# A change to a kernel

A Trainium2 kernel in Tile. Each change is traced through the code before it is run; then its result is given, and at the end why.

## The inputs

From the reference program:

~~~python
D_MODEL = 2048
BATCH = 1
SEQ = 256
DEPTH = 1
N_META = 16
D_MIX = 2 * D_MODEL
D_CONV = D_MIX // 2
CONV_GROUPS = 16
SHORT_CONV_W = 3
D_SSM = D_MIX - D_CONV
SSM_HEAD_DIM = 64
SSM_HEADS = D_SSM // SSM_HEAD_DIM
SSM_GROUPS = 8
SSM_HEADS_PER_GROUP = SSM_HEADS // SSM_GROUPS
SSM_STATE = 128
SSM_CONV_W = 4
CHUNK = 128
SSD_FRONT_PAD = CHUNK - N_META
D_XBC = D_SSM + 2 * SSM_GROUPS * SSM_STATE
D_IN_PROJ = 3 * D_CONV + D_SSM + D_XBC + SSM_HEADS
D_FF = 4 * D_MODEL
EPS = 1e-6
DT_MIN = 1e-3
DT_MAX = 1e-1
kernel_name = "hymba_shortconv_ssd_hybrid_layer"
_first_inputs = setup_inputs
_narrow_inputs = setup_inputs
~~~

## The kernel

This version passes the check below. Parts that the changes do not touch are left out, as marked.

~~~python
from contextlib import ExitStack, nullcontext
import numpy as np
import concourse.bass as bass
import concourse.tile as tile
from concourse import mybir
from concourse._compat import with_exitstack
F32 = mybir.dt.float32
F32R = mybir.dt.float32r
AF = mybir.ActivationFunctionType
ALU = mybir.AluOpType
AX = mybir.AxisListType
P = 128
D = 2048
SEQ = 256
META = 16
T = SEQ + META
KD = D // P
DFF = 4 * D
NFF = DFF // P
NCONV = 16
TAIL = 3
FL = {(1,0,2):(0,1),(1,1,0):(2,3)}
TCARGS = dict(schedule_with_timeline_sim=True)
NGRP = 8
EPS = 1e-6
O_B, O_C, O_V, O_Z, O_X = 0, 2048, 4096, 6144, 8192
O_SB, O_SC, O_DT = 10240, 11264, 12288
V_G0, V_GCN, V_GSN, V_SCW, V_CW, V_CB, V_DSK, V_DTB, V_AL, V_G2 = (
    0, 16, 32, 48, 96, 224, 256, 272, 273, 274)
NV = 290
C_ID, C_MASK, C_REP, C_SEL, C_M4, C_HOT, C_NS = (
    0, 128, 256, 384, 392, 396, 402)
NCST = 786
def bc(ap, axis, shape):
    return ap.unsqueeze(axis).broadcast_to(shape)
@with_exitstack
def hymba_layer(ctx: ExitStack, tc: tile.TileContext, ht, x, meta, vec, cst, g1, g3,
                w_in, w_out, w_ff1, w_ff2, out):
    nc = tc.nc
    PSUM = bass.MemoryType.PSUM
# ... lines 41 to 46 left out
    const = ctx.enter_context(tc.tile_pool(name="const", bufs=1))
    ring = ctx.enter_context(tc.tile_pool(name="ring", bufs=3))
    raws = ctx.enter_context(tc.tile_pool(name="raws", bufs=3, side="right"))
    yctx = ctx.enter_context(ExitStack())
    ybuf = yctx.enter_context(tc.tile_pool(name="ybuf", bufs=1, side="right"))
    nctx = ctx.enter_context(ExitStack())
    nrm = nctx.enter_context(tc.tile_pool(name="nrm", bufs=1, side="right"))
    pm = ctx.enter_context(tc.tile_pool(name="pm", bufs=4, space=PSUM))
    pa = ctx.enter_context(tc.tile_pool(name="pa", bufs=3, space=PSUM))
    pn = ctx.enter_context(tc.tile_pool(name="pn", bufs=1, space=PSUM))
    def banks(i):
        if i % 2 == 0:
            return [pm.tile([P, 512], F32, tag="mm", name="mm") for _ in range(4)]
        return ([pa.tile([P, 512], F32, tag="aux", name="mm") for _ in range(3)]
                + [pn.tile([P, 512], F32, tag="n", name="mm")])
    def auxbank():
        return pa.tile([P, 512], F32, tag="aux", name="aux")
    def rsqrt(r, v, t, u, meanwhile=None):
        act(t, v, AF.Sqrt)
        if meanwhile:
            meanwhile()
        else:
            ts(u, v, -0.5, None, op0=ALU.mult)
        nc.vector.reciprocal(r, t)
        mul(t, r, r)
        mul(t, t, u)
        stt(r, t, 1.5, r, op0=ALU.add, op1=ALU.mult)
    aux, clock = [], [0]
    def later(delay, fn):
        aux.append((clock[0] + delay, fn))
    def chain(steps):
        if steps:
            (delay, fn), rest = steps[0], steps[1:]
            def run():
                fn()
                chain(rest)
            later(delay, run)
    def pump():
        clock[0] += 1
        due = [a for a in aux if a[0] <= clock[0]]
        if due:
            first = min(due, key=lambda a: a[0])
            aux.remove(first)
            first[1]()
    def drain():
        while aux:
            pump()
    def kp(w, k0, nk, c0, n):
        return w[k0 * P:(k0 + nk) * P, c0:c0 + n].rearrange("(k p) n -> p k n", p=P)
# ... lines 96 to 99 left out
    pieces = []
# ... lines 101 to 110 left out
    base_out = len(pieces)
# ... lines 112 to 114 left out
    base_ff2 = len(pieces)
    pieces += [(2, [(0, 1024, kp(w_ff2, k, 2, 1024 * h, 1024))]) for h in range(2) for k in k_ff]
    parts = {}
    def fetch(i, which=("raw", "wh", "wl")):
        nk = pieces[i][0]
        got = []
        for t, d, n in (("raw", F32, 3), ("wh", F32R, 3), ("wl", F32R, 2)):
            if t not in which:
                continue
            if t == "raw":
                pool = raws
            elif i == base_ff1 - 1:
                pool, n = last, 1
            elif t == "wl" and i >= base_out + 2 and i % 3 == (1 if i < base_ff1 else 2):
                pool, n = wl3, 1
            else:
                pool = ring
            tile_ = pool.tile([P, 2048], d, tag=t, name=t, bufs=n)
            got.append(tile_.rearrange("p (k n) -> p k n", k=nk))
        return got
    def rows_in(i, raw, ks):
        for lo, hi, src in pieces[i][1]:
            nc.sync.dma_start(raw[:, ks, lo:hi], src[:, ks])
    def halve(raw, wh, wl, ks):
        nc.scalar.copy(wh[:, ks], raw[:, ks])
        nc.vector.tensor_sub(wl[:, ks], raw[:, ks], wh[:, ks])
    seven, sums = {}, {}
    def add_up(i):
        if i not in seven or i in sums:
            return
        raw = fetch(i, ("raw",))[0]
        rows_in(i, raw, slice(0, 2))
        t, th, tl = seven[i]()
        nc.vector.tensor_sub(t[:, 0:2], raw[:, :, 512:], raw[:, 0].rearrange("p (a n) -> p a n", a=2))
        nc.vector.tensor_sub(t[:, 2], raw[:, 1, 512:], t[:, 0])
        nc.vector.tensor_sub(t[:, 3], raw[:, 1, :512], t[:, 2])
        for half in (slice(0, 2), slice(2, 4)):
            nc.scalar.copy(th[:, half], t[:, half])
        nc.vector.tensor_sub(tl, t, th)
        sums[i] = (raw, th, tl)
    def load(i):
        if i >= len(pieces) or i in parts:
            return
        nk, ff1 = pieces[i][0], base_ff1 <= i < base_ff2
        if i in seven:
            add_up(i)
            raw, th, tl = sums[i]
            wh, wl = fetch(i, ("wh", "wl"))
            halve(raw, wh, wl, slice(1, 2))
            nc.scalar.copy(wh[:, 0, :512], raw[:, 0, :512])
            nc.vector.tensor_sub(wl[:, 0, :512], raw[:, 0, :512], wh[:, 0, :512])
            parts[i] = (wh, wl)
            return
        raw, wh, wl = fetch(i)
        rows_in(i, raw, slice(0, nk))
        for k in range(0, nk, 1 if ff1 else nk // 2):
            if ff1:
                g = vcol(V_G2 + (i - base_ff1) % 4 * 4 + k)
                act(wh[:, k], raw[:, k], AF.Copy, scale=g)
                stt(wl[:, k], raw[:, k], g, wh[:, k].bitcast(F32), op0=ALU.mult, op1=ALU.subtract)
            elif i < base_out + 2:
                halve(raw, wh, wl, slice(k, k + nk // 2))
            else:
                nc.scalar.copy(wh[:, k], raw[:, k])
        if not ff1 and i >= base_out + 2:
            nc.vector.tensor_sub(wl, raw, wh)
        parts[i] = (wh, wl)
    def piece(i):
        for d in range(3):
            load(i + d)
        return parts[i]
    vec_sb = const.tile([P, NV], F32, name="vec_sb")
    cst_sb = const.tile([P, NCST], F32, name="cst_sb")
    ident = cst_sb[:, C_ID:C_ID + P]
    ones = const.tile([P, P], F32, name="ones")
    nc.vector.memset(ones, 1.0)
    nsel = nrm.tile([P, 6, 64], F32R, name="nsel")
    hot = nrm.tile([P, 6, P], F32R, name="hot")
    rhl = nrm.tile([P, SEQ], F32R, name="rhl")
    def vcol(i):
        return vec_sb[:, i:i + 1]
    yt = [ybuf.tile([P, 2, SEQ], F32, tag=f"y{i}", name=f"y{i}") for i in range(16)]
    def scratch(tag, dtype=F32):
        t = nrm.tile([P, 2, SEQ], dtype, tag=tag, name=tag)
        return t.rearrange("p a b -> p (a b)")
    quarters = {}
    def sumsq(q, y2, rows):
        sq, sqh, sql = scratch("sq"), scratch("sqh", F32R), scratch("sql", F32R)
# ... lines 203 to 208 left out
        def products():
            if q not in quarters:
                quarters[q] = [pn.tile([P, 512], F32, tag="n", name="nps"), 0]
# ... lines 212 to 222 left out
    def norm_rows(q):
        ps = quarters[q][0]
        v = scratch("nv")[:64, :SEQ]
        rt = scratch("nr")[:64]
        r, t = rt[:, :SEQ], rt[:, SEQ:]
        ts(v, ps[:64, :SEQ], EPS, None, op0=ALU.add)
        rsqrt(r, v, t, v)
        nc.vector.tensor_copy(rhl[:64], r)
        nc.vector.tensor_sub(rhl[32:64], r[32:64], rhl[32:64])
    def norm_apply(q, i):
        rb = auxbank()
        if i < 2:
            y2, gcol, slots = yt[2 * q + i], V_GCN + 4 * q + 2 * i, (2 * i, 2 * i + 1)
        else:
            y2, gcol, slots = yt[8 + 2 * q + i - 2], V_GSN + 4 * q + 2 * (i - 2), (2 + i,)
        for n, slot in enumerate(slots):
            mm(rb[:, n * SEQ:(n + 1) * SEQ], lhsT=hot[:, slot], rhs=rhl, start=True, stop=True)
        for t in range(2):
            n = t if i < 2 else 0
            stt(y2[:, t], y2[:, t], vcol(gcol + t), rb[:, n * SEQ:(n + 1) * SEQ],
                op0=ALU.mult, op1=ALU.mult)
    with ExitStack() as p1:
        xxp = p1.enter_context(tc.tile_pool(name="xxp", bufs=1))
        xp = p1.enter_context(tc.tile_pool(name="xp", bufs=1, side="right"))
        sp = p1.enter_context(tc.tile_pool(name="sp", bufs=1))
        XX = [xxp.tile([P, 2, T], F32R, name=f"XX{k}") for k in range(KD)]
        XH, XL = ([x[:, i] for x in XX] for i in range(2))
        R0 = xp.tile([P, T], F32, name="R0")
        R0sq = xp.tile([P, T], F32, name="R0sq")
        dtt = xp.tile([P, 4, 32], F32, name="dtt")
        hlx = xp.tile([P, 2, P], F32, name="hlx")
        ah = xp.tile([P, 2, 4, P], F32R, name="ah")
        ecs = xp.tile([P, 2, 32], F32, name="ecs")
        carry = xp.tile([P, 32], F32, name="carry")
        xs0 = sp.tile([P, 2, T], F32, tag="xs", name="hs0", bufs=2)
        hs = [xs0[:, 0], xs0[:, 1]] + [yt[k].rearrange("p a b -> p (a b)")[:, :T] for k in range(2, KD)]
        wdt = sp.tile([P, 2, 256], F32, tag="xd", name="wdt").rearrange("p a b -> p (a b)")
        warm = xp.tile([P, 1], F32, name="warm")
        act(warm, ones[:, 0:1], AF.Square)
        nc.sync.dma_start(vec_sb[:, :V_GCN], vec[:, :V_GCN])
        rq = xp.tile([P, 3, 3], F32, name="rq")
        def split_input(k):
            if k % 4 == 0:
                first.append(fetch(k // 4))
                parts[k // 4] = first[-1][1:]
            one = slice(k % 4, k % 4 + 1)
            nc.sync.dma_start(hs[k], ht[k * P:(k + 1) * P, :])
            rows_in(k // 4, first[-1][0], one)
            halve(*first[-1], one)
            act(XH[k], hs[k], AF.Copy, scale=vcol(V_G0 + k))
            stt(XL[k], hs[k], vcol(V_G0 + k), XH[k].bitcast(F32), op0=ALU.mult, op1=ALU.subtract)
            if k == 8:
                nc.sync.dma_start(vec_sb[:, V_GCN:], vec[:, V_GCN:])
                nc.sync.dma_start(cst_sb, cst)
        first = []
        def norm_input(k):
            xg = sp.tile([P, T], F32, tag="acc", name="xg", bufs=3)
            stt(xg, hs[k], vcol(V_G0 + k), R0, op0=ALU.mult, op1=ALU.mult)
            nc.scalar.copy(XH[k], xg)
            nc.vector.tensor_sub(XL[k], xg, XH[k])
        def input_norms():
            v, r, t = rq[:, 0], rq[:, 1], rq[:, 2]
            nc.vector.memset(v, 0.0)
            for i, (src, n) in enumerate(((meta, META), (x[:P], P), (x[P:], P))):
                xn = raws.tile([P, 2048], F32, tag="raw", name="xn")[:n]
                nc.sync.dma_start(xn, src)
                act(xn, xn, AF.Square, accum_out=v[:n, i:i + 1])
            ts(v, v, 1.0 / D, EPS, op0=ALU.mult, op1=ALU.add)
            rsqrt(r, v, t, v)
            dg = sp.tile([P, T], F32, tag="th", name="dg", bufs=2)
            ps = auxbank()
            for i, (lo, n) in enumerate(((0, META), (META, P), (META + P, P))):
                ts(dg[:n, lo:lo + n], ident[:n, :n], r[:n, i:i + 1], None, op0=ALU.mult)
                mm(ps[:, lo:lo + n], lhsT=ones[:n], rhs=dg[:n, lo:lo + n], start=True, stop=True)
            nc.scalar.copy(R0, ps[:, :T])
            act(R0sq, R0, AF.Square)
        def small(tag, dtype=F32):
            if tag not in ("e", "d", "sts"):
                return scratch(tag, dtype)
            shape = [P, 2, 256] if tag == "sts" else [P, 4, P]
            t = sp.tile(shape, dtype, tag=tag, name="dt_" + tag, bufs=2 if tag == "d" else 1)
            return t.rearrange("p a b -> p (a b)")
        dts = {}
        def dt_proj():
# ... lines 307 to 321 left out
            dts["dv"] = dv
        def dt_softplus(step):
            if step == 0:
                dts.update(zip(("e", "s", "q", "p", "dt"),
# ... lines 326 to 343 left out
        def dt_decay():
# ... lines 345 to 349 left out
            an = sp.tile([32, 1], F32, tag="an", name="an")
# ... lines 351 to 359 left out
            dl = sp.tile([32, 32], F32, tag="dl", name="dl")
# ... lines 361 to 379 left out
        def dt_stack():
# ... lines 381 to 389 left out
            for c in range(2):
# ... lines 391 to 393 left out
                for lo, hi, src in ((0, 32, ahf), (32, 64, alo)):
                    mul(ah[lo:hi, c], bc(src[lo:hi, cs], 1, [32, 4, P]),
                                         bc(m4[lo:hi], 2, [32, 4, P]))
                for lo, hi in ((64, 96), (96, 128)):
                    nc.vector.tensor_copy(ah[lo:hi, c], bc(m4[lo:hi], 2, [32, 4, P]))
        def dt_consts():
            ts(vec_sb[:, V_CW:V_DSK], vec_sb[:, V_CW:V_DSK], 0.5, None, op0=ALU.mult)
            nc.vector.tensor_copy(nsel.rearrange("p i m -> p (i m)"), cst_sb[:, C_NS:C_NS + 384])
            for i in range(6):
                nc.vector.tensor_copy(hot[:, i], cst_sb[:, C_HOT + i:C_HOT + i + 1].broadcast_to([P, P]))
            nc.vector.memset(rhl.bitcast(F32), 0.0)
        pers = p1.enter_context(tc.tile_pool(name="pers", bufs=1))
        xem, bmt = [], []
        for i in range(2):
            a = pers.tile([P, 256], F32, name=f"xem{i}")
            b = pers.tile([P, P], F32, name=f"bmt{i}")
            nc.gpsimd.memset(a, 0.0)
            nc.gpsimd.memset(b, 0.0)
            xem.append(a)
            bmt.append(b)
        def conv4(ps, ft, width, off, dst):
            n = off + width
            raw = sp.tile([P, T], F32, tag="ev", name="ev", bufs=2)
            nc.scalar.copy(raw[:, :n], ps)
            acc = sp.tile([P, T], F32, tag="acc", name="acc", bufs=3)[:, :width]
            th = sp.tile([P, T], F32, tag="th", name="th", bufs=2)[:, :width]
# ... lines 420 to 428 left out
        def silu2(dst, z):
            th = sp.tile([P, T], F32, tag="th", name="th", bufs=2)
            act(th[:, :SEQ], z, AF.Tanh, scale=0.5)
            stt(dst, th[:, :SEQ], 1.0, z, op0=ALU.add, op1=ALU.mult)
        def first_gate(g, t):
            mul(sz[g][:, t], sz[g][:, t], R0[:, META:])
            silu2(sz[g][:, t], sz[g][:, t])
        def heads(ap):
            return ap.rearrange("p (h d) -> p h d", h=4)
        def ssd(g, xs, bf, cf):
            xe, bm = xem[g % 2], bmt[g % 2]
            sel = cst_sb[:, C_SEL + g:C_SEL + g + 1]
            xd = sp.tile([P, 2, 256], F32, tag="xd", name="xd")
            xe1 = sp.tile([P, 256], F32, tag="xe1", name="xe1")
            b1 = sp.tile([P, P], F32, tag="b1", name="b1")
            cb = sp.tile([P, 2, P], F32, tag="cb", name="cb")
            sts = sp.tile([P, 2, 256], F32, tag="sts", name="sts")
            yk = sp.tile([P, 2, 256], F32, tag="e", name="yk")
            ds = []
            got = {}
            def dts_of(i, n):
                return bc(dtt[:n, i, 4 * g:4 * g + 4], 2, [n, 4, 64])
            def flip_x():
                t1 = auxbank()
                for c in range(2):
                    for t in range(2):
                        tr(t1[:, (2 * c + t) * P:(2 * c + t + 1) * P],
                           xs[:, t, META + P * c:META + P * (c + 1)], ident)
                for c in range(2):
                    mul(heads(xd[:, c]), heads(t1[:, c * 256:(c + 1) * 256]), dts_of(c, P))
                mul(heads(xe1), heads(t1[:, 0:256]), dts_of(2, P))
            def flip_b():
                t2 = auxbank()
                for t in range(2):
                    tr(t2[:META, t * P:(t + 1) * P], xs[:, t, :META], ident)
                tr(t2[:META, 256:384], bf[:, :META], ident)
                tr(t2[:, 384:512], bf[:, META:META + P], ident)
                mul(heads(xe[:META]), heads(t2[:META, 0:256]), dts_of(3, META))
                nc.scalar.copy(bm[:META], t2[:META, 256:384])
                nc.scalar.copy(b1, t2[:, 384:512])
            def c_times_b():
                cbp = auxbank()
                for c in range(2):
                    mm(cbp[:, c * P:(c + 1) * P], lhsT=bf[:, META + P * c:META + P * (c + 1)],
                       rhs=cf[:, P * c:P * (c + 1)], start=True, stop=True)
                mul(cb, cbp[:, :256].rearrange("p (a b) -> p a b", a=2),
                    bc(cst_sb[:, C_MASK:C_MASK + P], 1, [P, 2, P]))
            def states():
                s_ = auxbank()
                mm(s_[:, 0:256], lhsT=bm, rhs=xe, start=True, stop=True)
                mm(s_[:, 256:512], lhsT=b1, rhs=xe1, start=True, stop=True)
                nc.scalar.copy(sts[:, 0], s_[:, 0:256])
                mul(heads(sts[:, 1]), heads(sts[:, 0]), bc(carry[:, 4 * g:4 * g + 4], 2, [P, 4, 64]))
                nc.vector.tensor_add(sts[:, 1], sts[:, 1], s_[:, 256:512])
            def within(c):
                def run():
                    lg = sp.tile([P, P], F32R, tag="lg", name="lg", bufs=2)
                    ts(lg, hlx[:, c], sel, None, op0=ALU.mult)
                    def products():
                        pd = auxbank()
                        mm(pd, lhsT=lg, rhs=ah[:, c].rearrange("p r l -> p (r l)"), start=True, stop=True)
                        d_ = sp.tile([P, 4, P], F32, tag="d", name="d_", bufs=2)
                        df = d_.rearrange("p r l -> p (r l)")
                        ts(df, pd, 0.0, None, op0=ALU.min)
                        act(df, df, AF.Exp)
                        ds.append(d_)
                        mul(d_, d_, bc(cb[:, c], 1, [P, 4, P]))
                    later(1, products)
                return run
            def from_start():
                po = auxbank()
                for c in range(2):
                    mm(po[:, 256 * c:256 * (c + 1)], lhsT=cf[:, P * c:P * (c + 1)], rhs=sts[:, c],
                       start=True, stop=True)
                for c in range(2):
                    mul(heads(yk[:, c]), heads(po[:, 256 * c:256 * (c + 1)]),
                        bc(ecs[:, c, 4 * g:4 * g + 4], 2, [P, 4, 64]))
            def outputs(c):
                if c == 0:
                    got["y"] = auxbank()
                for t in range(2):
                    for j in range(2):
                        r = 2 * t + j
                        mm(got["y"][64 * j:64 * (j + 1), t * 256 + c * P:t * 256 + (c + 1) * P],
                           lhsT=xd[:, c, r * 64:(r + 1) * 64], rhs=ds[c][:, r], start=True, stop=True)
            def flip_y():
                yo = auxbank()
                for c in range(2):
                    for t in range(2):
                        tr(yo[:, t * 256 + c * P:t * 256 + (c + 1) * P], yk[:, c, t * P:(t + 1) * P], ident)
                y2 = yt[8 + g]
                nc.vector.tensor_add(y2, y2, yo.rearrange("p (t l) -> p t l", t=2))
                stt(y2, sz.pop(g), 0.5, y2, op0=ALU.mult, op1=ALU.mult)
            def gate():
                y2 = yt[8 + g]
                for t in range(2):
                    stt(y2[:, t], xs[:, t, META:], vcol(V_DSK + 2 * g + t),
                        got["y"][:, t * SEQ:(t + 1) * SEQ], op0=ALU.mult, op1=ALU.add)
            def norm():
                sumsq(g // 2, yt[8 + g], (4 + g % 2,))
            chain([(5, flip_x), (1, flip_b), (1, c_times_b), (1, within(0)),
                   (1, states), (1, within(1)), (1, from_start), (1, lambda: outputs(0)), (1, lambda: outputs(1)),
                   (0, gate), (1, flip_y), (1, norm)])
        def product(o, wh, wl, k, f, kk, lo, both):
            fs = slice(f * P, (f + 1) * P)
            n, last = T - lo, kk == KD - 1
            if both:
                mm(o[:, :2 * n].rearrange("p (i t) -> p i t", i=2), lhsT=wh[:, k, fs], rhs=XX[kk][:, :, lo:],
                   start=(kk == 0), stop=False)
            else:
                mm(o[:, :n], lhsT=wh[:, k, fs], rhs=XH[kk][:, lo:], start=(kk == 0), stop=False)
                mm(o[:, :n], lhsT=wh[:, k, fs], rhs=XL[kk][:, lo:], start=False, stop=False)
            mm(o[:, :n], lhsT=wl[:, k, fs], rhs=XH[kk][:, lo:], start=False, stop=last)
        def whole(dst, ps):
            nc.scalar.copy(dst, ps[:, SEQ:])
            nc.vector.tensor_add(dst, dst, ps[:, :SEQ])
        t_lo = {"z": META, "b": META, "c": META - 2, "v": META - 2}
        for gi, (kind, idx) in enumerate(groups):
# ... lines 547 to 549 left out
            if kind == "s":
                xs = sp.tile([P, 2, T], F32, tag="xs", name="xs", bufs=2)
                bf = sp.tile([P, T], F32, tag="bf", name="bf", bufs=2)
                cf = sp.tile([P, SEQ], F32, tag="cf", name="cf", bufs=2)
            elif kind == "z":
                for g in (2 * idx, 2 * idx + 1):
                    sz[g] = sp.tile([P, 2, SEQ], F32, tag="sz", name="sz", bufs=2)
            elif kind == "c":
                cs_t = sp.tile([P, 4, SEQ + 2], F32, tag="cs", name="cs_t")
            for j in range(4):
# ... lines 560 to 562 left out
                if gi > 0 or j == 3:
                    for d in range(3):
                        load(4 * gi + j + d)
                if gi == 1 and j == 1:
                    input_norms()
                    nc.sync.dma_start(wdt.rearrange("p (k n) -> p k n", k=KD), kp(w_in, 0, KD, O_DT, 32))
                wh, wl = parts[4 * gi + j]
                if gi == 4:
                    for k in range(4 * j, 4 * j + 4):
                        norm_input(k)
                fmajor = gi > 0 or j == 3
                if not fmajor:
                    for k in range(4):
                        for f in range(4):
                            product(ps[f], wh, wl, k, f, 4 * j + k, META, False)
                for f in range(4):
# ... lines 579 to 606 left out
                    elif kind == "v":
                        ft = 4 * idx + f
                        q = sp.tile([P, T], F32, tag="ev", name="q", bufs=2)[:, :SEQ + 2]
# ... lines 610 to 614 left out
                    else:
                        yy = yt[2 * idx + f // 2][:, f % 2]
                        gate = o
                        if both:
                            gate = sp.tile([P, T], F32, tag="ev", name="gate", bufs=2)[:, :SEQ]
# ... lines 620 to 632 left out
    wl3 = ctx.enter_context(tc.tile_pool(name="wl3", bufs=1))
    h2p = ctx.enter_context(tc.tile_pool(name="h2p", bufs=1, reuse_waits="tile"))
    jit = ctx.enter_context(tc.tile_pool(name="jit", bufs=3))
    left = ctx.enter_context(tc.tile_pool(name="left", bufs=1))
    def tok_stationary(base, korder, src, parity, dst, gain, ssq, r, tail, done, between, late=None, sixth=None,
                       fast=((), ()), mixp=None, half_gain=None):
        npc = len(korder)
        split, mixed = {}, {}
        for h in range(2):
            for i in fast[h]:
                seven[base + npc * h + i] = room
        def prep(i):
            if i <= 2 * npc:
                load(base + i)
            if i >= 2 * npc or i in split:
                return
            yh = jit.tile([P, 2, SEQ], F32R, tag="jh", name="jh")
            yl = jit.tile([P, 2, SEQ], F32R, tag="jl", name="jl")
            s = src[korder[i % npc] // 2]
            nc.scalar.copy(yh, s)
            nc.vector.tensor_sub(yl, s, yh)
            split[i] = (yh, yl)
            if base + i in seven:
                a11, a21, a12, a22 = (s[:, k, P * b:P * (b + 1)] for k in range(2) for b in range(2))
                a = left.tile([P, 4, P], F32, tag="junk", name="js")
                ah_, al_ = mixes()
                nc.vector.tensor_add(a[:, 0], a21, a22)
                nc.vector.tensor_sub(a[:, 1], a[:, 0], a11)
                nc.vector.tensor_sub(a[:, 2], a11, a21)
                nc.vector.tensor_sub(a[:, 3], a12, a[:, 1])
                nc.scalar.copy(ah_, a)
                nc.vector.tensor_sub(al_, a, ah_)
                mixed[i] = (ah_, al_)
        def products(o, h, i, blk, nb):
            ns, bs = slice(512 * nb, 512 * (nb + 1)), slice(blk * P, (blk + 1) * P)
            wh, wl = parts[base + npc * h + i]
            yh, yl = split[npc * h + i]
            for k in range(2):
                first, last = i == 0 and k == 0, i == npc - 1 and k == 1
                mm(o, lhsT=yh[:, k, bs], rhs=wh[:, k, ns], start=first, stop=False)
                mm(o, lhsT=yh[:, k, bs], rhs=wl[:, k, ns], start=False, stop=False)
                mm(o, lhsT=yl[:, k, bs], rhs=wh[:, k, ns], start=False, stop=last)
        def mixes():
            got = mixp().rearrange("p (i k t) -> p i k t", i=2, k=4)
            return got[:, 0], got[:, 1]
        def seven_products(d, x, h, i, first, last):
            wh, wl = parts[base + npc * h + i]
            _, th, tl = sums[base + npc * h + i]
            yh, yl = split[npc * h + i]
            ah_, al_ = mixed[npc * h + i]
            def w(k, nb):
                return wh[:, k, 512 * nb:512 * (nb + 1)], wl[:, k, 512 * nb:512 * (nb + 1)]
            def y(k, blk):
                return yh[:, k, blk * P:(blk + 1) * P], yl[:, k, blk * P:(blk + 1) * P]
            def a(j):
                return ah_[:, j], al_[:, j]
            def t(j):
                return th[:, j], tl[:, j]
            for o, (lh, ll), (rh, rl) in ((x[0], y(0, 0), w(0, 0)), (d[0], y(1, 0), w(1, 0)), (x[1], a(0), t(0)),
                                          (x[3], a(2), t(1)), (d[1], a(3), w(1, 1)), (x[2], a(1), t(2)),
                                          (d[2], y(1, 1), t(3))):
                own = any(o is b for b in x)
                mm(o, lhsT=lh, rhs=rh, start=first and own, stop=False)
                mm(o, lhsT=lh, rhs=rl, start=False, stop=False)
                mm(o, lhsT=ll, rhs=rh, start=False, stop=last and own)
                pump()
        def part(h, blk, nb):
            return dst[blk][:, 512 * (2 * h + nb):512 * (2 * h + nb + 1)]
        def spread_shared(x, h):
            add = nc.vector.tensor_add
            e11, e12, e21, e22 = (part(h, blk, nb) for blk in range(2) for nb in range(2))
            nc.scalar.copy(e11, x[0])
            nc.scalar.copy(e22, x[1])
            add(e12, e11, x[2])
            add(e21, e12, x[3])
            add(e12, e12, e22)
            add(e22, e21, e22)
        def shared_late(four):
            _, hi, lo = room()
            for j, blk in ((0, 0), (1, 1)):
                nc.scalar.copy(hi[:, j], part(1, blk, 1))
                nc.vector.tensor_sub(lo[:, j], part(1, blk, 1), hi[:, j])
                later(3 + j, lambda j=j, blk=blk: [mm(four[2 * blk + 1], lhsT=idr, rhs=e[:, j], start=False, stop=False)
                                                  for e in (hi, lo)])
        def leave(o, h, blk, nb):
            i = 2 * h + nb
            ns = slice(512 * i, 512 * (i + 1))
# ... lines 720 to 732 left out
                def last_gain():
                    mul(dst[blk][:, ns], o, gain[i])
                rstd(r[:, blk:blk + 1], blk, (lambda: late.append(last_gain)) if late == [blk] else last_gain)
        for h in range(2):
# ... lines 737 to 741 left out
            for i in range(n):
                if sixth and h == 0 and i == 6:
                    gain = sixth()
                for d in range(3):
                    prep(npc * h + i + d)
                add_up(base + npc * h + i + 3)
                if i in fast[h]:
                    if i == fast[h][0]:
                        shared = banks(parity + h + 1)
                    seven_products(four, shared, h, i, i == fast[h][0], i == fast[h][-1])
                    continue
                for blk in range(2):
# ... lines 754 to 774 left out
    def square_sum(ap, total):
        junk = left.tile([P, 512], F32, tag="junk", name="junk")
        act(junk, ap, AF.Square, accum_out=total)
    def mean_square(v, sums):
        nc.vector.reduce_sum(v, sums, axis=AX.X)
        ts(v, v, 1.0 / D, EPS, op0=ALU.mult, op1=ALU.add)
    def rstd(dst, blk, meanwhile=None):
        rsqrt(dst, *(rv[:, blk, i:i + 1] for i in range(3)), meanwhile)
    def room(n=3):
        return [h2p.tile([P, 2048], d, tag=f"h2{c}", name=n_).rearrange("p (k n) -> p k n", k=4)
                for c, (n_, d) in enumerate((("t", F32), ("th", F32R), ("tl", F32R))[:n])]
    def mixp():
        return h2p.tile([P, 1024], F32R, tag="h23", name="mix")
    idr = left.tile([P, P], F32R, name="idr")
    nc.vector.tensor_copy(idr, ident)
    hres = left.tile([P, 2, D], F32, name="hres")
    ssq = left.tile([P, 3, 2, 4], F32, name="ssq")
    rr = left.tile([P, 3, 2], F32, name="rr")
    rv = left.tile([P, 2, 3], F32, name="rv")
    rg = left.tile([P, 1024], F32, tag="rg", name="rg")
    R2, dg2 = rg[:, :SEQ], rg[:, SEQ:2 * SEQ].rearrange("p (b t) -> p b t", b=2)
    xpool = ExitStack()
    last = xpool.enter_context(tc.tile_pool(name="last", bufs=1))
    xr = xpool.enter_context(tc.tile_pool(name="xr", bufs=1))
    xt = [xr.tile([P, D], F32, name=f"xt{blk}") for blk in range(2)]
    for blk in range(2):
        nc.scalar.dma_start(xt[blk], x[blk * P:(blk + 1) * P, :])
    def first_gain():
        drain()
        nctx.close()
        gains = xpool.enter_context(tc.tile_pool(name="gains", bufs=1))
        g1t = gains.tile([P, D], F32, name="g1t")
        nc.scalar.dma_start(g1t, g1.partition_broadcast(P).rearrange("p a b -> p (a b)"))
        return [g1t[:, 512 * i:512 * (i + 1)] for i in range(4)]
    flips, H2 = {}, {}
    def residual(blk, cs=range(4)):
        r = rr[:, 0, blk:blk + 1]
        for c in cs:
            step = P if (blk, c) == (1, 0) else 512
            for lo in range(512 * c, 512 * (c + 1), step):
                ns = slice(lo, lo + step)
                end = stt(hres[:, blk, ns], hres[:, blk, ns], r, xt[blk][:, ns], op0=ALU.mult, op1=ALU.add)
        return end
    def flip(blk, c):
        tp = flips[blk][c].rearrange("p (k t) -> p k t", k=4)
        bs = slice(blk * P, (blk + 1) * P)
        hi, lo = (H2[c][:, :, i, bs] for i in range(2))
        for k in range(4):
            flips["last"] = tr(tp[:, k], hres[:, blk, (4 * c + k) * P:(4 * c + k + 1) * P], ident)
        step = 1 if (blk, c) == (1, 0) else 4
        for k in range(0, 4, step):
            ks = slice(k, k + step)
            end_act = nc.scalar.copy(hi[:, ks], tp[:, ks])
            end_dve = nc.vector.tensor_sub(lo[:, ks], tp[:, ks], hi[:, ks])
        return end_act, end_dve
    def open_h2():
        yctx.close()
        for c in range(4):
            H2[c] = h2p.tile([P, 4, 2, SEQ], F32R, tag=f"h2{c}", name=f"h2{c}")
        flips[0] = banks(0)
    def between(blk, nb, i):
        for c in FL.get((blk, nb, i), ()):
            if not flips:
                open_h2()
            flip(0, c)
        return flips.pop("last", None)
    late = [1]
    tok_stationary(base_out, k_out, yt, 0, [hres[:, 0], hres[:, 1]], None, ssq[:, 0], rr[:, 0], TAIL,
                   lambda blk: blk or residual(blk), between, late, first_gain, ((7, 10), (2, 6, 10)), mixp)
# ... lines 844 to 846 left out
    def first_products(blk, j):
        bs = slice(blk * P, (blk + 1) * P)
        wh, wl = parts[base_ff1 + j]
        for k in range(4):
            hi, lo = (H2[j][:, k, i, bs] for i in range(2))
            mm(start[blk], lhsT=hi, rhs=wh[:, k], start=(j + k == 0), stop=False)
            mm(start[blk], lhsT=hi, rhs=wl[:, k], start=False, stop=False)
            mm(start[blk], lhsT=lo, rhs=wh[:, k], start=False, stop=(j + k == 6))
# ... lines 855 to 866 left out
    hbp = ctx.enter_context(tc.tile_pool(name="hbp", bufs=1, reuse_waits="tile"))
    hb = [hbp.tile([P, 2, SEQ], F32, tag=f"h{i}", name=f"h{i}") for i in range(NFF // 2)]
    def second_norm():
        for blk in range(2):
# ... lines 871 to 875 left out
        def spread():
            r2p = auxbank()
            for blk in range(2):
                mm(r2p[:, blk * P:(blk + 1) * P], lhsT=ones, rhs=dg2[:, blk], start=True, stop=True)
            nc.scalar.copy(R2, r2p[:, :SEQ])
        later(3, spread)
    tctx = ctx.enter_context(ExitStack())
    tpool = tctx.enter_context(tc.tile_pool(name="tpool", bufs=2))
    def second(ft, o):
        t_ = tpool.tile([P, SEQ], F32, tag="t", name="t_")
        if ft < 4:
            stt(t_, o, 0.0, R2, op0=ALU.max, op1=ALU.mult)
        else:
            nc.scalar.copy(t_, o[:, SEQ:])
            nc.vector.tensor_add(t_, t_, o[:, :SEQ])
            stt(t_, t_, 0.0, R2, op0=ALU.max, op1=ALU.mult)
        act(hb[ft // 2][:, ft % 2], t_, AF.Square)
# ... lines 893 to 904 left out
    def first_flip(blk):
        flat = left.tile([P, 512], F32, tag="junk", name="flat")
        nc.scalar.copy(flat, start[blk])
        def run():
            for f in range(4):
                tr(start[2 + f // 2][:, f % 2 * SEQ + blk * P:f % 2 * SEQ + (blk + 1) * P],
                   flat[:, f * P:(f + 1) * P], ident)
            if blk == 1:
                later(1, lambda: [second(f, start[2 + f // 2][:, f % 2 * SEQ:(f % 2 + 1) * SEQ]) for f in range(4)])
            else:
                first_flip(1)
        later(2, run)
    first_flip(0)
    for n in range(1, 16):
        ps = banks(n)
        for j in range(4):
            wh, wl = piece(base_ff1 + 4 * n + j)
            for f in range(4):
                fs = slice(f * P, (f + 1) * P)
                o = ps[f]
                for k in range(4):
# ... lines 926 to 933 left out
    fgp = ctx.enter_context(tc.tile_pool(name="fgp", bufs=1, side="right"))
    fg = [fgp.tile([P, D], F32, name=f"fg{blk}") for blk in range(2)]
    half = left.tile([P, 1024], F32, tag="rg", name="g3h")
    def g3_half(h):
        nc.scalar.dma_start(half, g3[:, 1024 * h:1024 * (h + 1)].partition_broadcast(P).rearrange("p a b -> p (a b)"))
        return [half[:, 512 * (i % 2):512 * (i % 2 + 1)] for i in range(4)]
    def result(blk):
        r = rr[:, 2, blk:blk + 1]
        for nb in range(4):
            ns = slice(512 * nb, 512 * (nb + 1))
            stt(fg[blk][:, ns], fg[blk][:, ns], r, hres[:, blk, ns], op0=ALU.mult, op1=ALU.add)
            nc.sync.dma_start(out[blk * P:(blk + 1) * P, ns], fg[blk][:, ns])
    tok_stationary(base_ff2, k_ff, hb, 0, fg, None, ssq[:, 2], rr[:, 2], 3, result, lambda *a: None,
                   fast=(range(4, 29, 4), range(2, 27, 4)), mixp=mixp, half_gain=g3_half)
def _constants():
    c = np.zeros((P, NCST), np.float32)
    p = np.arange(P)
    c[p, C_ID + p] = 1.0
    c[:, C_MASK:C_MASK + P] = np.where(p[None, :] >= p[:, None], 1.0, 0.0)
    c[p % 32, C_REP + p] = 1.0
    for g in range(NGRP):
        c[:, C_SEL + g] = (p % 32) // 4 == g
    for r in range(4):
        c[:, C_M4 + r] = (p % 32) % 4 == r
    for i in range(6):
        c[:, C_HOT + i] = (p % 32 == i) & (p < 64)
        for m in (i, 32 + i):
            c[:, C_NS + 64 * i + m] = 1.0 / 128 if i < 4 else 1.0 / 256
    return c
def kernel(**inputs):
# ... lines 964 to 966 left out
    def cols(v):
        return np.asarray(v).reshape(-1, P).T
    vec = np.concatenate([
# ... lines 970 to 975 left out
        np.tile(a["dt_bias"][0], 4)[:, None], np.tile(a["a_log"][0], 4)[:, None],
# ... lines 977 to 991 left out
    nc = bacc.Bacc("TRN2", target_bir_lowering=False, num_devices=1, dynamic_dma_scratch_size=256)
    args = [nc.dram_tensor(n, v.shape, F32, kind="ExternalInput").ap() for n, v in arrays.items()]
    args.append(nc.dram_tensor("out", (SEQ, D), F32, kind="ExternalOutput").ap())
# ... lines 995 to 999 left out
~~~

## The check

Each version is built for the chip and then run in the instruction-level simulator with its race detector on. The run must end, and the outputs must be finite and agree with the reference within bounds. A version can fail by a data race, a semaphore race, a deadlock, NaN or inf, wrong values, a read of memory that it has not written, or a refusal by the build. The simulator fills memory that was never written with NaN and refuses most reads of bytes that still belong to an earlier tile. Tile gives a tile its slot at its first write; tiles of one tag take their slots in the order in which the code first writes them, while other ready work may be reordered; a deadlock over slots is found when the kernel is built.

## Change 1, to the kernel above

~~~diff
--- before.py
+++ after.py
@@ -47,6 +47,7 @@
     const = ctx.enter_context(tc.tile_pool(name="const", bufs=1))
     ring = ctx.enter_context(tc.tile_pool(name="ring", bufs=3))
     raws = ctx.enter_context(tc.tile_pool(name="raws", bufs=3, side="right"))
+    dram = ctx.enter_context(tc.tile_pool(name="dram", bufs=1, space=bass.MemoryType.DRAM))
     yctx = ctx.enter_context(ExitStack())
     ybuf = yctx.enter_context(tc.tile_pool(name="ybuf", bufs=1, side="right"))
     nctx = ctx.enter_context(ExitStack())
@@ -138,31 +139,46 @@
     def halve(raw, wh, wl, ks):
         nc.scalar.copy(wh[:, ks], raw[:, ks])
         nc.vector.tensor_sub(wl[:, ks], raw[:, ks], wh[:, ks])
-    seven, sums = {}, {}
-    def add_up(i):
-        if i not in seven or i in sums:
+    OUT7 = [(7, 9, 11, 13), (2, 4, 6, 8, 10)]
+    FF7 = [range(2, 29, 2), range(2, 27, 2)]
+    order7 = [base + 32 // (2 if base == base_out else 1) * h + i
+              for base, sets in ((base_out, OUT7), (base_ff2, FF7)) for h in range(2) for i in sets[h]]
+    seven, begun, pres, todo = set(order7), {}, [], list(order7)
+    def ahead(step):
+        if step == 0:
+            if not todo:
+                return
+            i = todo.pop(0)
+            begun[i] = pres[-1].tile([P, 2048], F32, tag="pre", name="pre")
+            (_, _, src), = pieces[i][1]
+            nc.gpsimd.dma_start(begun[i].rearrange("p (k n) -> p k n", k=2), src)
+            begun["last"] = i
             return
-        raw = fetch(i, ("raw",))[0]
-        rows_in(i, raw, slice(0, 2))
-        t, th, tl = seven[i]()
-        nc.vector.tensor_sub(t[:, 0:2], raw[:, :, 512:], raw[:, 0].rearrange("p (a n) -> p a n", a=2))
-        nc.vector.tensor_sub(t[:, 2], raw[:, 1, 512:], t[:, 0])
-        nc.vector.tensor_sub(t[:, 3], raw[:, 1, :512], t[:, 2])
-        for half in (slice(0, 2), slice(2, 4)):
-            nc.scalar.copy(th[:, half], t[:, half])
-        nc.vector.tensor_sub(tl, t, th)
-        sums[i] = (raw, th, tl)
+        i = begun.get("last")
+        if i is None:
+            return
+        w11, w12, w21, w22 = (begun[i][:, 512 * j:512 * (j + 1)] for j in range(4))
+        if step == 1:
+            nc.vector.tensor_sub(w11, w12, w11)
+            nc.vector.tensor_sub(w12, w22, w12)
+        else:
+            nc.vector.tensor_sub(w22, w22, w11)
+            nc.vector.tensor_sub(w21, w21, w22)
+            kept = dram.tile([P, 2048], F32, name=f"u{i}")
+            nc.gpsimd.dma_start(kept, begun[i])
+            begun[i], begun["last"] = kept, None
     def load(i):
         if i >= len(pieces) or i in parts:
             return
         nk, ff1 = pieces[i][0], base_ff1 <= i < base_ff2
         if i in seven:
-            add_up(i)
-            raw, th, tl = sums[i]
-            wh, wl = fetch(i, ("wh", "wl"))
-            halve(raw, wh, wl, slice(1, 2))
-            nc.scalar.copy(wh[:, 0, :512], raw[:, 0, :512])
-            nc.vector.tensor_sub(wl[:, 0, :512], raw[:, 0, :512], wh[:, 0, :512])
+            tiles = [t.rearrange("p k n -> p (k n)")[:, :1536] for t in fetch(i)]
+            raw, wh, wl = tiles
+            (_, _, src), = pieces[i][1]
+            nc.sync.dma_start(raw[:, :512], src[:, 0, :512])
+            nc.sync.dma_start(raw[:, 512:], src[:, 1])
+            nc.scalar.copy(wh, raw)
+            nc.vector.tensor_sub(wl, raw, wh)
             parts[i] = (wh, wl)
             return
         raw, wh, wl = fetch(i)
@@ -184,7 +200,7 @@
             load(i + d)
         return parts[i]
     vec_sb = const.tile([P, NV], F32, name="vec_sb")
-    cst_sb = const.tile([P, NCST], F32, name="cst_sb")
+    cst_sb = const.tile([P, C_NS], F32, name="cst_sb")
     ident = cst_sb[:, C_ID:C_ID + P]
     ones = const.tile([P, P], F32, name="ones")
     nc.vector.memset(ones, 1.0)
@@ -261,6 +277,7 @@
         act(warm, ones[:, 0:1], AF.Square)
         nc.sync.dma_start(vec_sb[:, :V_GCN], vec[:, :V_GCN])
         rq = xp.tile([P, 3, 3], F32, name="rq")
+        ns_sb = scratch("sq")[:, :NCST - C_NS]
         def split_input(k):
             if k % 4 == 0:
                 first.append(fetch(k // 4))
@@ -273,7 +290,8 @@
             stt(XL[k], hs[k], vcol(V_G0 + k), XH[k].bitcast(F32), op0=ALU.mult, op1=ALU.subtract)
             if k == 8:
                 nc.sync.dma_start(vec_sb[:, V_GCN:], vec[:, V_GCN:])
-                nc.sync.dma_start(cst_sb, cst)
+                nc.sync.dma_start(cst_sb, cst[:, :C_NS])
+                nc.sync.dma_start(ns_sb, cst[:, C_NS:])
         first = []
         def norm_input(k):
             xg = sp.tile([P, T], F32, tag="acc", name="xg", bufs=3)
@@ -398,11 +416,12 @@
                     nc.vector.tensor_copy(ah[lo:hi, c], bc(m4[lo:hi], 2, [32, 4, P]))
         def dt_consts():
             ts(vec_sb[:, V_CW:V_DSK], vec_sb[:, V_CW:V_DSK], 0.5, None, op0=ALU.mult)
-            nc.vector.tensor_copy(nsel.rearrange("p i m -> p (i m)"), cst_sb[:, C_NS:C_NS + 384])
+            nc.vector.tensor_copy(nsel.rearrange("p i m -> p (i m)"), ns_sb)
             for i in range(6):
                 nc.vector.tensor_copy(hot[:, i], cst_sb[:, C_HOT + i:C_HOT + i + 1].broadcast_to([P, P]))
             nc.vector.memset(rhl.bitcast(F32), 0.0)
         pers = p1.enter_context(tc.tile_pool(name="pers", bufs=1))
+        pres.append(p1.enter_context(tc.tile_pool(name="pre1", bufs=2, side="right")))
         xem, bmt = [], []
         for i in range(2):
             a = pers.tile([P, 256], F32, name=f"xem{i}")
@@ -567,6 +586,9 @@
                     input_norms()
                     nc.sync.dma_start(wdt.rearrange("p (k n) -> p k n", k=KD), kp(w_in, 0, KD, O_DT, 32))
                 wh, wl = parts[4 * gi + j]
+                if gi >= 8:
+                    for step in ((0,), (1,), (2,))[(4 * (gi - 8) + j) % 3]:
+                        ahead(step)
                 if gi == 4:
                     for k in range(4 * j, 4 * j + 4):
                         norm_input(k)
@@ -635,12 +657,20 @@
     jit = ctx.enter_context(tc.tile_pool(name="jit", bufs=3))
     left = ctx.enter_context(tc.tile_pool(name="left", bufs=1))
     def tok_stationary(base, korder, src, parity, dst, gain, ssq, r, tail, done, between, late=None, sixth=None,
-                       fast=((), ()), mixp=None, half_gain=None):
+                       fast=((), ()), half_gain=None):
         npc = len(korder)
         split, mixed = {}, {}
-        for h in range(2):
-            for i in fast[h]:
-                seven[base + npc * h + i] = room
+        line = [npc * h + i for h in range(2) for i in fast[h]]
+        ut, th, tl, mixes = room()
+        def sums_in(n):
+            if n < len(line):
+                nc.sync.dma_start(ut, begun[base + line[n]])
+        def sums_split(n):
+            if n < len(line):
+                for half in (slice(0, 1024), slice(1024, 2048)):
+                    nc.scalar.copy(th[:, half], ut[:, half])
+                    nc.vector.tensor_sub(tl[:, half], ut[:, half], th[:, half])
+                sums_in(n + 1)
         def prep(i):
             if i <= 2 * npc:
                 load(base + i)
@@ -655,7 +685,7 @@
             if base + i in seven:
                 a11, a21, a12, a22 = (s[:, k, P * b:P * (b + 1)] for k in range(2) for b in range(2))
                 a = left.tile([P, 4, P], F32, tag="junk", name="js")
-                ah_, al_ = mixes()
+                ah_, al_ = (mixes[:, line.index(i) % 2, j] for j in range(2))
                 nc.vector.tensor_add(a[:, 0], a21, a22)
                 nc.vector.tensor_sub(a[:, 1], a[:, 0], a11)
                 nc.vector.tensor_sub(a[:, 2], a11, a21)
@@ -672,29 +702,27 @@
                 mm(o, lhsT=yh[:, k, bs], rhs=wh[:, k, ns], start=first, stop=False)
                 mm(o, lhsT=yh[:, k, bs], rhs=wl[:, k, ns], start=False, stop=False)
                 mm(o, lhsT=yl[:, k, bs], rhs=wh[:, k, ns], start=False, stop=last)
-        def mixes():
-            got = mixp().rearrange("p (i k t) -> p i k t", i=2, k=4)
-            return got[:, 0], got[:, 1]
         def seven_products(d, x, h, i, first, last):
             wh, wl = parts[base + npc * h + i]
-            _, th, tl = sums[base + npc * h + i]
             yh, yl = split[npc * h + i]
             ah_, al_ = mixed[npc * h + i]
-            def w(k, nb):
-                return wh[:, k, 512 * nb:512 * (nb + 1)], wl[:, k, 512 * nb:512 * (nb + 1)]
+            def w(j):
+                return wh[:, 512 * j:512 * (j + 1)], wl[:, 512 * j:512 * (j + 1)]
             def y(k, blk):
                 return yh[:, k, blk * P:(blk + 1) * P], yl[:, k, blk * P:(blk + 1) * P]
             def a(j):
                 return ah_[:, j], al_[:, j]
             def t(j):
-                return th[:, j], tl[:, j]
-            for o, (lh, ll), (rh, rl) in ((x[0], y(0, 0), w(0, 0)), (d[0], y(1, 0), w(1, 0)), (x[1], a(0), t(0)),
-                                          (x[3], a(2), t(1)), (d[1], a(3), w(1, 1)), (x[2], a(1), t(2)),
-                                          (d[2], y(1, 1), t(3))):
+                return th[:, 512 * j:512 * (j + 1)], tl[:, 512 * j:512 * (j + 1)]
+            for j, (o, (lh, ll), (rh, rl)) in enumerate((
+                    (x[1], a(0), t(0)), (x[3], a(2), t(1)), (d[2], y(1, 1), t(2)), (x[2], a(1), t(3)),
+                    (d[1], a(3), w(2)), (x[0], y(0, 0), w(0)), (d[0], y(1, 0), w(1)))):
                 own = any(o is b for b in x)
                 mm(o, lhsT=lh, rhs=rh, start=first and own, stop=False)
                 mm(o, lhsT=lh, rhs=rl, start=False, stop=False)
                 mm(o, lhsT=ll, rhs=rh, start=False, stop=last and own)
+                if j == 3:
+                    sums_split(line.index(npc * h + i) + 1)
                 pump()
         def part(h, blk, nb):
             return dst[blk][:, 512 * (2 * h + nb):512 * (2 * h + nb + 1)]
@@ -708,7 +736,7 @@
             add(e12, e12, e22)
             add(e22, e21, e22)
         def shared_late(four):
-            _, hi, lo = room()
+            hi, lo = (e.rearrange("p (j n) -> p j n", j=4) for e in (th, tl))
             for j, blk in ((0, 0), (1, 1)):
                 nc.scalar.copy(hi[:, j], part(1, blk, 1))
                 nc.vector.tensor_sub(lo[:, j], part(1, blk, 1), hi[:, j])
@@ -744,7 +772,9 @@
                     gain = sixth()
                 for d in range(3):
                     prep(npc * h + i + d)
-                add_up(base + npc * h + i + 3)
+                if npc * h + i == max(0, line[0] - 3):
+                    sums_in(0)
+                    sums_split(0)
                 if i in fast[h]:
                     if i == fast[h][0]:
                         shared = banks(parity + h + 1)
@@ -780,11 +810,10 @@
         ts(v, v, 1.0 / D, EPS, op0=ALU.mult, op1=ALU.add)
     def rstd(dst, blk, meanwhile=None):
         rsqrt(dst, *(rv[:, blk, i:i + 1] for i in range(3)), meanwhile)
-    def room(n=3):
-        return [h2p.tile([P, 2048], d, tag=f"h2{c}", name=n_).rearrange("p (k n) -> p k n", k=4)
-                for c, (n_, d) in enumerate((("t", F32), ("th", F32R), ("tl", F32R))[:n])]
-    def mixp():
-        return h2p.tile([P, 1024], F32R, tag="h23", name="mix")
+    def room():
+        ut, th, tl, mix = (h2p.tile([P, 2048], d, tag=f"h2{c}", name=n)
+                           for c, (n, d) in enumerate((("ut", F32), ("th", F32R), ("tl", F32R), ("mix", F32R))))
+        return ut, th, tl, mix.rearrange("p (s i k t) -> p s i k t", s=2, i=2, k=4)
     idr = left.tile([P, P], F32R, name="idr")
     nc.vector.tensor_copy(idr, ident)
     hres = left.tile([P, 2, D], F32, name="hres")
@@ -840,7 +869,7 @@
         return flips.pop("last", None)
     late = [1]
     tok_stationary(base_out, k_out, yt, 0, [hres[:, 0], hres[:, 1]], None, ssq[:, 0], rr[:, 0], TAIL,
-                   lambda blk: blk or residual(blk), between, late, first_gain, ((7, 10), (2, 6, 10)), mixp)
+                   lambda blk: blk or residual(blk), between, late, first_gain, OUT7)
     drain()
     flips[1] = banks(1)
     start = banks(0)
@@ -881,6 +910,7 @@
         later(3, spread)
     tctx = ctx.enter_context(ExitStack())
     tpool = tctx.enter_context(tc.tile_pool(name="tpool", bufs=2))
+    pres.append(tctx.enter_context(tc.tile_pool(name="pre2", bufs=1, side="right")))
     def second(ft, o):
         t_ = tpool.tile([P, SEQ], F32, tag="t", name="t_")
         if ft < 4:
@@ -919,6 +949,8 @@
         ps = banks(n)
         for j in range(4):
             wh, wl = piece(base_ff1 + 4 * n + j)
+            if j != 1:
+                ahead((0, 0, 1, 2)[j])
             for f in range(4):
                 fs = slice(f * P, (f + 1) * P)
                 o = ps[f]
@@ -944,7 +976,7 @@
             stt(fg[blk][:, ns], fg[blk][:, ns], r, hres[:, blk, ns], op0=ALU.mult, op1=ALU.add)
             nc.sync.dma_start(out[blk * P:(blk + 1) * P, ns], fg[blk][:, ns])
     tok_stationary(base_ff2, k_ff, hb, 0, fg, None, ssq[:, 2], rr[:, 2], 3, result, lambda *a: None,
-                   fast=(range(4, 29, 4), range(2, 27, 4)), mixp=mixp, half_gain=g3_half)
+                   fast=FF7, half_gain=g3_half)
 def _constants():
     c = np.zeros((P, NCST), np.float32)
     p = np.arange(P)
@@ -989,7 +1021,7 @@
         "w_ff1": np.ascontiguousarray(a["w_ff1"][0]),
         "w_ff2": np.ascontiguousarray(a["w_ff2"][0]),
     }
-    nc = bacc.Bacc("TRN2", target_bir_lowering=False, num_devices=1, dynamic_dma_scratch_size=256)
+    nc = bacc.Bacc("TRN2", target_bir_lowering=False, num_devices=1, dynamic_dma_scratch_size=1024)
     args = [nc.dram_tensor(n, v.shape, F32, kind="ExternalInput").ap() for n, v in arrays.items()]
     args.append(nc.dram_tensor("out", (SEQ, D), F32, kind="ExternalOutput").ap())
     with tile.TileContext(nc, **TCARGS) as tc:
~~~

### Trace

1. The diff, hunk by hunk.
 - A `dram` pool is added (bufs=1, DRAM space).
 - `add_up` is replaced by `OUT7`, `FF7`, `order7`, `todo`, `begun` and `ahead(step)`, which uses `pres[-1]` tiles with tag `pre`. In `load`, seven-product pieces become flat [P,1536].
 - `cst_sb` shrinks to `C_NS` columns. `ns_sb = scratch("sq")[:, :384]` gets its own DMA and is read in `dt_consts`.
 - Pool `pre1` (bufs=2, right) is opened in phase 1. `ahead` is called for `gi >= 8`.
 - `tok_stationary` gains `line`, `sums_in`, `sums_split`, one `room()` per call and a two-slot mix. `seven_products` is reordered and `shared_late` reuses `th`/`tl`.
 - Pool `pre2` (bufs=1, right) is opened. `ahead` is called for n = 1..15. The dynamic DMA scratch becomes 1024.

2. Constants. `NCST - C_NS` = 786 - 402 = 384, and nsel is 6*64 = 384 columns. `nc.sync.dma_start(ns_sb, cst[:, C_NS:])` writes exactly what `tensor_copy(nsel..., ns_sb)` reads. `C_HOT + 5` = 401 lies inside `cst_sb[:, :402]`. Could another `sq` tile take the slot first? The printed user of "sq" is `sumsq`, whose norm products belong after `dt_consts` fills nsel. The call site of `dt_consts` is left out, so nothing further rests on it.

3. Algebra of the sums. Flat quarters of `begun[i]` are w11, w12, w21, w22. Step 1 writes w12-w11 = t0 into quarter 0, then w22-w12 = t1 into quarter 1. Step 2 writes w22-t0 = t2 into quarter 3, then w21-t2 = t3 into quarter 2. So the stored order is t0, t1, t3, t2. New products: x[1] with t(0), x[3] with t(1), d[2] with t(2), which is the old t3, and x[2] with t(3), which is the old t2. These match the removed list. In-place operands are the same range for input and output, not a shifted overlap, and no quarter is overwritten before its last use.

4. Weights. `raw[:, :512]` is w11 and `raw[:, 512:]` is `src[:, 1]`, that is w21 and w22. Then w(0) = w11 for x[0], w(1) = w21 for d[0], and w(2) = w22 for d[1]. These equal the old w(0,0), w(1,0), w(1,1). All 1536 columns are written before the copy.

5. Mix slots. `mixes[:, line.index(i) % 2, j]`: [P,2048] = 2*2*4*128. With items two apart, item i+2 is prepared at trip i before item i's products, in the other slot. Item i+4 takes the first slot at trip i+2, after item i's products are in program order. Tile adds the WAR wait.

6. `th`/`tl` refill. `sums_split(next)` comes after j == 3, and j = 0..3 are the only users of `t(...)`. Line entry n+1's load into `ut` follows the split of n. The start is at trip `max(0, line[0]-3)`: 4 for out, 0 for ff2. Each line entry is split once before its products. `shared_late` reshapes the same `th`/`tl` under program order. Closed.

7. Trip count of `ahead` in phase 1. How many groups are there? Kind "s" consumes xs (2 tiles), bf and cf, so 4 tiles of 128 for each of 8 ssm groups. "z" covers two g, so 4 groups. The b, c and v kinds have 2048 columns each, so 4 groups of 512 each. The total is 8+4+12 = 24, agreeing with O_DT = 12288 = 24*512. The list `groups` itself is left out, but the column offsets fix this count. With gi = 8..23 and j = 0..3 there are 64 calls, n = 0..63.
 n = 0: step 0, item 0 popped. n = 1: step 1. n = 2: step 2, `begun[i]` becomes the DRAM tile and "last" None. n = 30: step 0, item 10. n = 60, 61, 62: item 20 begun and finished. n = 63: 63 % 3 = 0, step 0 again, popping item 21.

8. What becomes of item 21? `order7` holds 4+5 out items, then 14 (`range(2,29,2)`) and 13 ff2 items, 36 in all. Item 21 is entry 12 of FF7[0], i = 26. Its `begun` entry is the `pre1` SBUF tile with raw weights, and `begun["last"] = base_ff2 + 26`. Phase 1 then ends, and with it `p1` and the `pre1` pool.

9. Is it finished later? The first later call is at n = 1, j = 0: `ahead((0, 0, 1, 2)[j])` is `ahead(0)`. `todo` still has 14 items, so there is no early return: item 22 is popped and `begun["last"] = i` overwrites the pending one. Calls at j = 2 and j = 3 then finish item 22. Trips n = 1..14 handle items 22..35. At n = 15 `todo` is empty and steps 1 and 2 return on None. Steps 1 and 2 never run for item 21. The schedule has 21 + 15 = 36 full triples, but the 64th call consumes one item without its triple.

10. Consequence. In the second `tok_stationary`, `line[12]` = 26, and `nc.sync.dma_start(ut, begun[base + line[n]])` takes `begun[base_ff2 + 26]`, the SBUF tile of the closed `pre1` pool. The shape [P,2048] fits, so no shape check stops it. The values would also be wrong (raw weights, not sums).

11. Does that tile's memory get reused meanwhile? Right side: raws 24 KiB, ybuf 32 KiB, nrm about 16 KiB, xp about 8 KiB, then pre1's 16 KiB, roughly 80 to 96 KiB from the right end. Left side after phase 1: const 3, ring 40, wl3 8, h2p 32, jit 12, left about 23, so near 118 KiB, then `last`, `xr` (16 KiB), `gains`, and later hbp's 64 KiB to about 182 KiB. The Trainium skill gives 224 KiB active per partition, so pre1 lies at about 128 to 144 KiB from the left, under `last`/`xr` and certainly under hbp. The bytes are taken by later tiles.

12. How does it break? A tile's release depends on all of its accessors, the late `sums_in` read included. The tiles of hbp (and `xt`) that overlap pre1 wait for that release. The late read writes `ut` in the ff2 call, after earlier uses of `ut`, `th` and `tl` by ff2 products that need `hb`, which sits in the waiting memory. The read waits for hb, and hb waits for the read: a cycle over space. If release instead ignored the late access, the read would meet hb's bytes, and the simulator would refuse it.

13. Remaining places. `nc.gpsimd.dma_start` between SBUF and DRAM is legal for that queue, and the reload of a finished `kept` tile is ordered by Tile's dependency on the DRAM tile. `pre2` with bufs=1 has its next write at the following n, after the store, which Tile orders.

14. Weighing. The algebra, layouts and mix slots hold. The certain fault is the orphaned item 21: begun at n = 63, never finished, and read from a closed pool in ff2. With releases waiting for all accessors, the build meets a slot cycle first. A refused read of another tile's bytes is the next most likely form, and wrong values come after that. The forecast is a deadlock.

Verdict before the run: it deadlocks (chance of passing: 4 in 100).

### Result

The version deadlocked.

~~~text
DeadlockException: Deadlock detected!
Tile raw_8938 (needed by I-8941, InstDMACopy from kernel.py::138) is waiting for a slot of tag 'raw' (without tag= or offset=, a tile's tag is its name) of pool 'raws' (bufs=3); all of that tag's slots are held by raw_8573, raw_8750, raw_8868.
Tile wh_8751 (needed by I-8754, InstActivation from kernel.py::189) is waiting for a slot of tag 'wh' (without tag= or offset=, a tile's tag is its name) of pool 'ring' (bufs=3); all of that tag's slots are held by wh_8494, wh_8535, wh_8585.
If the tiles on a line above must be live at the same time, raise bufs= for their tag or give some of them another tag.
  line 1027, in kernel: with tile.TileContext(nc, **TCARGS) as tc:
~~~

## Trying a fix

Steps 7 to 9 found it: n = 63 starts item 21, never finished and read only by ff2. Its pre1 space likely blocks `last`, so raw_8573 stays held. Then wh_8751 (line 189) and raw_8938 wait. The 64th call must go; ff1's 15 triples cover the rest.

~~~diff
--- before.py
+++ after.py
@@ -587,5 +587,5 @@
                     nc.sync.dma_start(wdt.rearrange("p (k n) -> p k n", k=KD), kp(w_in, 0, KD, O_DT, 32))
                 wh, wl = parts[4 * gi + j]
-                if gi >= 8:
+                if gi >= 8 and 4 * (gi - 8) + j < 63:
                     for step in ((0,), (1,), (2,))[(4 * (gi - 8) + j) % 3]:
                         ahead(step)
~~~

Phase 1 now makes 63 calls and finishes items 0 to 20; the trips n = 1 to 15 finish items 21 to 35, so every `begun` entry is a DRAM tile and no pre1 tile is read late. The last triple now ends at n = 15, j = 3, shortly before ff2. The left-out pool closings and orders never yet simulated, above all the DRAM round trip and shared th/tl, remain the risk; a pass is likelier than not. Chance of passing: 77 in 100.

The patched version passed the check.

The pass confirms that cutting the 64th call ends the deadlock. It does not show that a tile of the pool `last` was the blocked one, which was a guess, and the list `groups` stays left out; the patched version was not run on a chip. The patch cures the fault without added order: item 21 starts in ff1 instead of phase 1, and items 22 to 35 each start one trip later. "must go" is too strong: finishing item 21 inside phase 1 would also serve. "every `begun` entry" excludes `begun["last"]`, which is None.

## Why change 1 failed

A tile's release depends on all its accessors, so bytes of a closed pool stay held while a later read of its tile is still to come. Item 21 did not get its `ahead(1)` and `ahead(2)` before another `ahead(0)` replaced `begun["last"]`, so its `begun` entry stayed a `pre1` tile that only ff2 reads. Before the change `add_up(i)` fetched a piece, formed its sums and split them within one call, so no half-finished sums could outlive a pool.

On a chip. The build stops while the instructions are being ordered, so no program exists and nothing reaches a chip.

The trace in hindsight. Steps 7 to 9 decided it and hold. Step 7's 24 groups were inferred, `groups` being left out, and the pass with a bound of 63 agrees. Step 11's byte offsets rest partly on unprinted shapes and placement; which later tile lies over `pre1`, hbp's included, is not shown. Step 12's cycle therefore stands in kind, not in its named tiles, and its alternative is settled: the build stopped before any refused read. The patched version ends phase 1 on a finished item.

To carry over. When a staged pipeline is driven by a loop counter modulo its stage count, check that the last trip in each pool's lifetime ends a full cycle, and that no half-finished tile of a closing pool stays in a table read later, unless nothing that the late read waits for needs that tile's space.
